# A change to a kernel

A Trainium2 kernel in Tile for eight cores. Each change is traced through the code before it is run; then its result is given, and at the end why.

## The inputs

From the reference program:

~~~python
D_MODEL = 1024
BATCH = 1
SEQ = 512
DEPTH = 1
PLE_DIM = 256
D_POOL = 512
POOL_WINDOWS = (2, 4, 8, 16)
N_POOL_GROUPS = len(POOL_WINDOWS)
POOL_GROUP = D_POOL // N_POOL_GROUPS
D_ATTN = D_MODEL - D_POOL
N_HEADS = 8
HEAD_DIM = D_ATTN // N_HEADS
MOBA_BLOCK = 256
MOBA_TOPK = 3
Q_CHUNK = 32
NUM_BUCKETS = 32
MAX_DISTANCE = 128
D_FF = 2816
CONV_WIDTH = 3
EPS = 1e-6
D_IN = D_POOL + 3 * D_ATTN
kernel_name = "hybrid_pool_moba_convffn_block"
_drawn_inputs = setup_float32
def setup_float32(seed: int = 0) -> dict:
    key = jax.random.key(0)
    ks = jax.random.split(key, 20)
    f32 = jnp.float32
    nrm = lambda k, shape, s: jax.random.normal(k, shape, f32) * s
    gain = lambda k: 1.0 + nrm(k, (DEPTH, D_MODEL), 0.05)
    return {
        "x": nrm(ks[0], (BATCH, SEQ, D_MODEL), 1.0),
        "p": nrm(ks[1], (DEPTH, BATCH, SEQ, PLE_DIM), 1.0),
        "rel_bias": nrm(ks[2], (NUM_BUCKETS, N_HEADS), 0.5),
        "g_mix_pre": gain(ks[3]),
        "g_mix_post": gain(ks[4]),
        "g_ffn_pre": gain(ks[5]),
        "g_ffn_post": gain(ks[6]),
        "w_in": nrm(ks[7], (DEPTH, D_MODEL, D_IN), D_MODEL ** -0.5),
        "w_pool": nrm(ks[8], (DEPTH, N_POOL_GROUPS, POOL_GROUP, POOL_GROUP), POOL_GROUP ** -0.5),
        "pool_scale": 1.0 + nrm(ks[9], (DEPTH, D_POOL), 0.1),
        "w_out": nrm(ks[10], (DEPTH, D_MODEL, D_MODEL), D_MODEL ** -0.5),
        "w_up": nrm(ks[11], (DEPTH, D_MODEL, 2 * D_FF), D_MODEL ** -0.5),
        "conv_w": nrm(ks[12], (DEPTH, CONV_WIDTH, D_FF), CONV_WIDTH ** -0.5),
        "conv_b": nrm(ks[13], (DEPTH, D_FF), 0.02),
        "w_down": nrm(ks[14], (DEPTH, D_FF, D_MODEL), D_FF ** -0.5),
        "w_ple": nrm(ks[15], (DEPTH, PLE_DIM, D_MODEL), PLE_DIM ** -0.5),
        "w_ple_gate": nrm(ks[16], (DEPTH, D_MODEL, D_MODEL), D_MODEL ** -0.5),
    }
def setup_float32(seed=0):
    import zlib
    import numpy as np
    out = dict(_drawn_inputs(seed))
    spreads = {}
    factors = {'conv_b': 5.198}
    for name, (base, spread) in spreads.items():
        noise = np.random.default_rng([zlib.crc32(name.encode()), seed]).standard_normal(out[name].shape)
        drawn = base * np.exp(spread * noise) if base else spread * noise
        out[name] = __import__('jax').numpy.asarray(drawn.astype(out[name].dtype))
    for name, factor in factors.items():
        out[name] = (out[name] * factor).astype(out[name].dtype)
    return out
def setup_inputs():
    return {k: jnp.asarray(v).astype(jnp.bfloat16) for k, v in setup_float32(0).items()}
~~~

## The kernel

This version passes the check below.

~~~python
import numpy as np
import ml_dtypes
import concourse.bass as bass
from concourse import mybir
BF = mybir.dt.bfloat16
F32 = mybir.dt.float32
AF = mybir.ActivationFunctionType
ALU = mybir.AluOpType
AX = mybir.AxisListType
RG = [list(range(8))]
EPS = 1e-6
NEG = -1.0e30
def input_shard_spec():
    C = ("core_a", "core_b", "hbm")
    return {
        "rel_bias": (None, C),
        "conv_w": (None, None, C),
        "conv_b": (None, C),
        "w_down": (None, C, None),
    }
def _bucket(d):
    n = np.maximum(d, 0)
    nf = np.maximum(n, 1).astype(np.float32)
    large = 16 + (np.log(nf / np.float32(16)) / np.float32(np.log(8.0)) * np.float32(16)).astype(np.int32)
    large = np.minimum(large, 31)
    return np.where(n < 16, n, large)
def _consts():
    c = np.zeros((128, 1152), np.float32)
    c[:, 0:128] = np.eye(128)
    c[:, 128:256] = np.eye(128)[::-1]
    d = 511 - np.arange(639)
    for e in range(639):
        if d[e] >= 0:
            c[_bucket(d[e : e + 1])[0], 384 + e] = 1.0
        else:
            c[32, 384 + e] = 1.0
    c[0, 1024:1088] = 1.0
    c[1, 1088:1152] = 1.0
    bands = np.zeros((4, 128, 272), np.float32)
    s = np.arange(128)[:, None]
    t = np.arange(128)[None, :]
    for g, w in enumerate((2, 4, 8, 16)):
        inw = (t >= s) & (t - s < w)
        bands[g, :, 0:128] = inw / np.minimum(t + 1, w) - (t == s)
        bands[g, :, 128:256] = inw / w - (t == s)
        t2 = np.arange(16)[None, :] + 128
        bands[g, :, 256:272] = ((t2 >= s) & (t2 - s < w)) / w
    pair = np.zeros((128, 128), np.float32)
    for p in range(128):
        pair[p, p] = pair[p, (p + 64) % 128] = 1.0 / 1024
    b = ml_dtypes.bfloat16
    return c[:, 0:256].astype(b), c[0:33, 384:1152].astype(b), bands.astype(b), pair
def kernel(tc, ins, outs):
    nc = tc.nc
    out = outs[0]
    x = ins["x"][0]
    eye_np, sel_np, bands_np, pair_np = _consts()
    eye_d = nc.inline_tensor(eye_np, name="eye_c")
    sel_d = nc.inline_tensor(sel_np, name="sel_c")
    band_d = nc.inline_tensor(bands_np, name="band_c")
    pair_d = nc.inline_tensor(pair_np, name="pair_c")
    KT = ((0, 128), (128, 128), (256, 96))
    mm = nc.tensor.matmul
    with (
        tc.sbuf_pool(name="sb", bufs=1) as pool,
        tc.sbuf_pool(name="wk", bufs=3) as wk,
        tc.psum_pool(name="ps", bufs=7) as pp,
        tc.psum_pool(name="pd", bufs=1) as pdm,
        tc.manual_schedule(),
    ):
        def ps(shape=(128, 512), dt=F32):
            return pp.tile(list(shape), dt, tag="bank", name="bank")
        def sb(shape, dt, name):
            return pool.tile(list(shape), dt, name=name)
        def after(later, earlier):
            tc.add_manual_dep(
                later.ins, earlier.ins.name,
                mybir.DependencyInfo(mybir.DependencyClass.Sync, mybir.DependencyReason.DATA),
                reason="load order",
            )
        plr = sb([128, 4, 64], BF, "plr")
        atr = sb([128, 4, 64], BF, "atr")
        hg = [sb([128, 8, 256], BF, f"hg{c}") for c in range(2)]
        CH = ((0, 256), (256, 128), (384, 128))
        yr = [sb([128, 8, w], BF, f"yr{z}") for z, (_, w) in enumerate(CH)]
        allf = [sb([128, 8, 256], BF, f"allf{q}") for q in range(2)]
        shared = [t[:] for t in (plr, atr, *hg, *yr, *allf)]
        dm = pdm.tile([128, 512], F32, name="dm")
        zz = sb([128, 640], BF, "zz")
        def keep_busy(n):
            for _ in range(n):
                mm(dm[:], lhsT=zz[:, 512:640], rhs=zz[:, 0:512], start=True, stop=True)
        ld = nc.sync.dma_start
        ldg = nc.gpsimd.dma_start
        xT = [sb([128, 8, 128], BF, f"xT{i}") for i in range(4)]
        sq = [sb([128, 8, 128], BF, f"sq{i}") for i in range(4)]
        eye = sb([128, 256], BF, "eye")
        xload = [
            nc.sync.dma_start_transpose(out=xT[i][:], in_=x[128 * i : 128 * i + 128, :]) for i in range(4)
        ]
        ident = eye[:, 0:128]
        exch = eye[:, 128:256]
        rbx = sb([33, 1], BF, "rbx")
        sel = sb([33, 768], BF, "sel")
        gpre8 = sb([8, 128], BF, "gpre8")
        nc.vector.memset(rbx[32:33, :], NEG)
        nc.scalar.dma_start(out=eye[:], in_=eye_d[:, :])
        nc.scalar.dma_start(out=gpre8[:], in_=ins["g_mix_pre"][0].rearrange("(k p) -> k p", p=128))
        nc.scalar.dma_start(out=rbx[0:32, :], in_=ins["rel_bias"][:, :])
        nc.scalar.dma_start(out=sel[:], in_=sel_d[:, :])
        win = sb([128, 8, 4, 64], BF, "win")
        wv = ins["w_in"][0].rearrange("(k p) (s c) -> s p k c", p=128, s=4)
        SLOT = (3, 0, 1, 2)
        pidg = nc.gpsimd.partition_id()
        for s in (1, 2, 3, 0):
            dma = ldg(out=win[:, :, SLOT[s], :], in_=wv[s, :, :, bass.ds(pidg * 64, 64)])
            if s == 3:
                after(dma, xload[1])
        epst = sb([128, 1], F32, "epst")
        nc.vector.memset(epst[:], EPS)
        nc.vector.memset(zz[:], 0.0)
        mhalf = sb([128, 1], F32, "mhalf")
        nc.vector.memset(mhalf[:], -0.5)
        ones = sb([128, 128], BF, "ones")
        nc.vector.memset(ones[:], 1.0 / 1024)
        st = sb([128, 8], F32, "st")
        nc.vector.memset(st[:, 7:8], 0.0)
        wpz = sb([128, 4, 4, 128], BF, "wpz")
        nc.vector.memset(wpz[:], 0.0)
        warm0 = sb([1, 1], F32, "warm0")
        nc.scalar.activation(warm0[:], epst[0:1, :], AF.Abs_reciprocal_sqrt)
        psc4 = sb([4, 128], BF, "psc4")
        cw4 = sb([4, 352], BF, "cw4")
        pairm = sb([128, 128], F32, "pairm")
        wg = sb([128, 8, 4, 64], BF, "wg")
        gpre = sb([128, 8], BF, "gpre")
        def fold(s, eng=nc.vector):
            g3 = gpre[:].unsqueeze(2).to_broadcast([128, 8, 64])
            if s == 1:
                eng.scalar_tensor_tensor(
                    out=wg[:, :, 0, :], in0=win[:, :, 0, :], scalar=0.125, in1=g3, op0=ALU.mult, op1=ALU.mult
                )
            else:
                eng.tensor_tensor(wg[:, :, SLOT[s], :], win[:, :, SLOT[s], :], g3, op=ALU.mult)
        def square(i):
            nc.vector.tensor_tensor(sq[i][:], xT[i][:], xT[i][:], op=ALU.mult)
        keep_busy(6)
        square(0)
        pw_ = ps()
        pw2 = ps()
        pt = ps()
        wvec = sb([1, 640], BF, "wvec")
        Tb = sb([128, 512], BF, "Tb")
        mm(pt[:, 0:8], lhsT=gpre8[:], rhs=ident[0:8, 0:8], start=True, stop=True)
        nc.vector.tensor_copy(gpre[:], pt[:, 0:8])
        keep_busy(1)
        def bias_tile():
            mm(pw_[0:1, 0:320], lhsT=rbx[:], rhs=sel[:, 0:320], start=True, stop=True)
            mm(pw2[0:1, 0:320], lhsT=rbx[:], rhs=sel[:, 320:640], start=True, stop=True)
            nc.scalar.copy(wvec[:, 0:320], pw_[0:1, 0:320])
            wv_done = nc.scalar.copy(wvec[:, 320:640], pw2[0:1, 0:320])
            wv_ap = wvec[:]
            nc.scalar.dma_start(
                out=Tb[:], in_=bass.AP(tensor=wv_ap.tensor, offset=wv_ap.offset, ap=[wv_ap.ap[0], [1, 128], [1, 512]])
            )
            return wv_done
        fold(0, nc.gpsimd)
        for g in range(4):
            for hh in range(2):
                p0 = 32 * g + 16 * hh
                ldg(
                    out=wpz[p0 : p0 + 16, :, g, :],
                    in_=ins["w_pool"][0, g, 64 * hh : 64 * hh + 64].rearrange("(f a) d -> a f d", a=16),
                )
        ldg(out=psc4[:], in_=ins["pool_scale"][0].rearrange("(g d) -> g d", d=128))
        ldg(out=pairm[:], in_=pair_d[:, :])
        ldg(out=cw4[0:3, :], in_=ins["conv_w"][0])
        ldg(out=cw4[3:4, :], in_=ins["conv_b"][:, :])
        pid = nc.sync.partition_id()
        band = sb([128, 272], BF, "band")
        ld(out=band[:], in_=band_d[bass.ds(pid // 2, 1), :, :].rearrange("o s c -> (o s) c"))
        psc = sb([128, 4], F32, "psc")
        cvw = sb([128, 3, 4], F32, "cvw")
        def columns():
            pt = ps()
            mm(pt[:, 12:16], lhsT=psc4[:], rhs=ident[0:4, 0:4], start=True, stop=True)
            for kt, (o, n) in enumerate(KT):
                mm(pt[0:n, 4 * kt : 4 * kt + 4], lhsT=cw4[:, o : o + n], rhs=ident[0:4, 0:4], start=True, stop=True)
            nc.vector.tensor_copy(psc[:], pt[:, 12:16])
            nc.vector.tensor_copy(cvw[:, 0:2, :], pt[:, 0:8].rearrange("p (k c) -> p k c", k=2))
            nc.vector.tensor_copy(cvw[0:96, 2, :], pt[0:96, 8:12])
        ps_qk = [ps(), ps()]
        A = [ps() for _ in range(4)]
        qT = sb([64, 512], BF, "qT")
        kT = sb([64, 512], BF, "kT")
        vu = sb([128, 4, 128], BF, "vu")
        rcb = sb([128, 4, 129], F32, "rcb")
        OT = sb([64, 8, 64], BF, "OT")
        plT = sb([64, 8, 64], BF, "plT")
        ssum = sb([128, 4], F32, "ssum")
        nmax = sb([128, 4], F32, "nmax")
        rinv = sb([128, 4], F32, "rinv")
        def mean_sq(i):
            for k in range(8):
                mm(A[i][:, 0:128], lhsT=ones[:], rhs=sq[i][:, k, :], start=(k == 0), stop=(k == 7))
            for k in range(8):
                mm(A[i][:, 128:129], lhsT=sq[i][:, k, :], rhs=ones[:, 0:1], start=(k == 0), stop=(k == 7))
        def ms_scale(i):
            nc.scalar.activation(rcb[:, i, :], A[i][:, 0:129], AF.Abs_reciprocal_sqrt, bias=epst[:])
        def project_qk(i):
            ts = slice(128 * (i % 2), 128 * (i % 2) + 128)
            for k in range(8):
                mm(
                    ps_qk[i // 2][:, ts], lhsT=wg[:, k, 0:2, :].rearrange("p s c -> p (s c)"), rhs=xT[i][:, k, :],
                    start=(k == 0), stop=(k == 7),
                )
        def evac_qk(z):
            for dst, p0 in ((kT, 64), (qT, 0)):
                nc.vector.tensor_tensor(
                    dst[:, 256 * z : 256 * z + 256].rearrange("p (i t) -> p i t", i=2),
                    ps_qk[z][p0 : p0 + 64, 0:256].rearrange("p (i t) -> p i t", i=2),
                    rcb[p0 : p0 + 64, 2 * z : 2 * z + 2, 0:128], op=ALU.mult,
                )
        def project_vu(i):
            for k in range(8):
                mm(
                    ps_vu[i // 2][:, i % 2, :], lhsT=xT[i][:, k, :],
                    rhs=wg[:, k, 2:4, :].rearrange("p s c -> p (s c)"), start=(k == 0), stop=(k == 7),
                )
        def evac_vu(z):
            nc.vector.tensor_tensor(
                vu[:, 2 * z : 2 * z + 2, :], ps_vu[z][:],
                rcb[:, 2 * z : 2 * z + 2, 128:129].to_broadcast([128, 2, 128]), op=ALU.mult,
            )
        def pooling(i):
            c0 = 128 * i
            mm(
                ps_pl[0:64, c0 : c0 + 128], lhsT=vu[:, i, 64:128],
                rhs=band[:, 0:128] if i == 0 else band[:, 128:256], start=True, stop=(i == 0),
            )
            if i:
                mm(
                    ps_pl[0:64, c0 : c0 + 16], lhsT=vu[:, i - 1, 64:128], rhs=band[:, 256:272],
                    start=False, stop=True,
                )
        S, P, PT = {}, {}, {}
        def scores(i):
            c0, n = 128 * i, 128 * i + 128
            S[i] = ps()
            mm(S[i][:, 0:n], lhsT=exch, rhs=Tb[:, 512 - n : 512], start=True, stop=False)
            mm(S[i][:, 0:n], lhsT=qT[:, c0:n], rhs=kT[:, 0:n], start=False, stop=True)
        def rowmax(i):
            n = 128 * i + 128
            nc.vector.tensor_reduce(out=nmax[:, i : i + 1], in_=S[i][:, 0:n], op=ALU.max, axis=AX.X, negate=True)
        dgi = [sb([128, 128], BF, f"dgi{i}") for i in range(4)]
        def softmax(i):
            n = 128 * i + 128
            P[i] = sb([128, 512], BF, f"P{i}")
            nc.scalar.activation(
                P[i][:, 0:n], S[i][:, 0:n], AF.Exp, bias=nmax[:, i : i + 1], accum_out=ssum[:, i : i + 1]
            )
        def norm(i):
            nc.vector.reciprocal(rinv[:, i : i + 1], ssum[:, i : i + 1])
            nc.vector.tensor_scalar(
                out=dgi[i][:], in0=ident, scalar1=rinv[:, i : i + 1], scalar2=None, op0=ALU.mult
            )
        def flip_p(i):
            ptp = ps([128, 4, 128])
            for j in range(i + 1):
                mm(ptp[:, j, :], lhsT=P[i][:, 128 * j : 128 * j + 128], rhs=dgi[i][:], start=True, stop=True)
            return ptp
        def evac_p(i, ptp, eng):
            PT[i] = sb([128, 4, 128], BF, f"PT{i}")
            eng(PT[i][:, 0 : i + 1, :], ptp[:, 0 : i + 1, :])
        def values(i):
            ps_o = ps()
            for j in range(i + 1):
                mm(ps_o[0:64, 0:128], lhsT=vu[:, j, 0:64], rhs=PT[i][:, j, :], start=(j == 0), stop=(j == i))
            return nc.vector.tensor_copy(
                OT[:, :, 16 * i : 16 * i + 16], ps_o[0:64, 0:128].rearrange("p (j s) -> p s j", s=8)
            )
        mean_sq(0)
        nc.scalar.activation(sq[1][:], xT[1][:], AF.Square)
        ms_scale(0)
        fold(1)
        mean_sq(1)
        ms_scale(1)
        wv_done = bias_tile()
        wo_p = sb([128, 4, 1024], BF, "wo_p")
        wo_a = sb([128, 4, 1024], BF, "wo_a")
        wov = ins["w_out"][0]
        woav = wov[512:1024].rearrange("(r f a) n -> f r a n", r=8, f=4)
        xo = sb([128, 512], BF, "xo")
        xov = x.rearrange("(j s) (h f) -> h j s f", s=8, h=2)
        gb = {}
        for g in range(2):
            dma = ld(
                out=wo_p[:, 2 * g : 2 * g + 2, :],
                in_=wov[256 * g : 256 * g + 256, :].rearrange("(j p) n -> p j n", p=128),
            )
            if g == 0:
                after(dma, wv_done)
        for h in range(2):
            ld(out=xo[64 * h : 64 * h + 64, :], in_=xov[h, :, bass.ds(pid, 1), :].rearrange("j s f -> (j s) f"))
        po = sb([64, 256], BF, "po")
        pov = ins["p"][0, 0].rearrange("(j s) c -> j s c", s=8)
        ld(out=po[:], in_=pov[:, bass.ds(pid, 1), :].rearrange("j s c -> (j s) c"))
        def load_gain(nm):
            gb[nm] = sb([128, 512], BF, nm + "_b")
            for h in range(2):
                ld(
                    out=gb[nm][64 * h : 64 * h + 64, :],
                    in_=ins[nm][0:1, 512 * h : 512 * h + 512].to_broadcast([64, 512]),
                )
        for f in range(4):
            ld(out=wo_a[:, f, :], in_=woav[f])
        load_gain("g_mix_post")
        load_gain("g_ffn_pre")
        square(2)
        mean_sq(2)
        ms_scale(2)
        fold(2)
        project_qk(0)
        project_qk(1)
        square(3)
        evac_qk(0)
        project_qk(2)
        mean_sq(3)
        ms_scale(3)
        nc.scalar.activation(warm0[:], epst[0:1, :], AF.Exp)
        fold(3)
        project_qk(3)
        evac_qk(1)
        ps_vu = [ps([128, 2, 128])]
        project_vu(0)
        project_vu(1)
        scores(3)
        rowmax(3)
        scores(2)
        rowmax(2)
        evac_vu(0)
        scores(1)
        scores(0)
        rowmax(1)
        rowmax(0)
        ps_vu.append(ps([128, 2, 128]))
        project_vu(2)
        project_vu(3)
        with tc.collective(replica_groups=RG, shared_outs=shared, sems=9) as cc:
            sems = list(cc.sems)
            def exchange(dst, src, **word):
                sem = sems.pop(0)
                inc = cc.remote_dma_broadcast_einops(dst, src, remote_sem=sem, **word)
                cc.wait_inc(sem, inc, acquire=[dst])
            for i in (3, 2, 1, 0):
                softmax(i)
            norm(3)
            evac_vu(1)
            norm(2)
            norm(1)
            norm(0)
            ps_pl = ps()
            for i in range(4):
                pooling(i)
            nc.scalar.copy(plT[:].rearrange("p s j -> p j s"), ps_pl[0:64, :].rearrange("p (j s) -> p j s", s=8))
            exchange(plr[:], plT[:], rearrange="R (f a) S t -> S (R a) f t", sizes={"a": 16})
            tp3 = flip_p(3)
            evac_p(3, tp3, nc.scalar.copy)
            tp2 = flip_p(2)
            evac_p(2, tp2, nc.vector.tensor_copy)
            tp1 = flip_p(1)
            evac_p(1, tp1, nc.scalar.copy)
            tp0 = flip_p(0)
            evac_p(0, tp0, nc.vector.tensor_copy)
            jk = [wk.tile([128, 512], F32, name="junk") for _ in range(2)]
            nc.scalar.activation(jk[0][:], xo[:], AF.Square, accum_out=st[:, 6:7])
            nc.scalar.activation(warm0[:], ssum[0:1, 0:1], AF.Abs_reciprocal_sqrt)
            values(3)
            values(2)
            values(1)
            last_o = values(0)
            exchange(atr[:], OT[:], rearrange="R (f a) S t -> S (R a) f t", sizes={"a": 16})
            columns()
            keep_busy(1)
            ps_mx = ps([128, 4, 64])
            for g in range(4):
                for f in range(4):
                    mm(ps_mx[:, g, :], lhsT=wpz[:, f, g, :], rhs=plr[:, f, :], start=(f == 0), stop=(f == 3))
            mxT = sb([128, 4, 64], BF, "mxT")
            nc.vector.tensor_tensor(mxT[:], ps_mx[:], psc[:].unsqueeze(2).to_broadcast([128, 4, 64]), op=ALU.mult)
            ps_y = [ps(), ps()]
            def proj_out(cb, kts):
                for kt in kts:
                    src = mxT if kt < 4 else atr
                    w = wo_p if kt < 4 else wo_a
                    for h in range(2):
                        c0 = 512 * h + 256 * cb
                        mm(
                            ps_y[cb][64 * h : 64 * h + 64, 0:256], lhsT=src[:, kt % 4, :],
                            rhs=w[:, kt % 4, c0 : c0 + 256], start=(kt == 0), stop=(kt == 7),
                        )
            xog = sb([128, 512], F32, "xog")
            nc.vector.scalar_tensor_tensor(
                out=xog[:], in0=xo[:], scalar=2.0, in1=gb["g_mix_post"][:], op0=ALU.mult, op1=ALU.mult
            )
            xg2 = sb([128, 512], BF, "xg2")
            nc.vector.tensor_tensor(xg2[:], xo[:], gb["g_ffn_pre"][:], op=ALU.mult)
            proj_out(0, range(4))
            proj_out(1, range(4))
            proj_out(0, range(4, 8))
            proj_out(1, range(4, 8))
            wup = sb([128, 8, 2, 352], BF, "wup")
            wuv = ins["w_up"][0].rearrange("(k p) (s c) -> k p s c", p=128, s=2)
            KORD = [(c, b, h) for c in range(2) for b in range(2) for h in range(2)]
            for z, (c, b, h) in enumerate(KORD):
                kk = 4 * h + 2 * c + b
                dma = ld(out=wup[:, kk, :, :], in_=wuv[kk, :, :, bass.ds(pid * 352, 352)])
                if z == 0:
                    after(dma, last_o)
            wple = sb([128, 2, 1024], BF, "wple")
            ld(out=wple[:], in_=ins["w_ple"][0].rearrange("(k p) n -> p k n", p=128))
            yg = sb([128, 512], F32, "yg")
            ygg = sb([128, 512], BF, "ygg")
            r = sb([128, 3], F32, "r")
            cs = [slice(0, 256), slice(256, 512)]
            pra, prb = ps(), ps()
            for cb in range(2):
                nc.scalar.activation(jk[0][:, cs[cb]], ps_y[cb][:, 0:256], AF.Square, accum_out=st[:, cb : cb + 1])
                nc.vector.tensor_tensor(yg[:, cs[cb]], ps_y[cb][:, 0:256], gb["g_mix_post"][:, cs[cb]], op=ALU.mult)
                mm(pra[:, 0:1], lhsT=pairm[:], rhs=st[:, cb : cb + 1], start=(cb == 0), stop=(cb == 1))
            for cb in range(2):
                nc.scalar.activation(
                    jk[0][:, cs[cb]], yg[:, cs[cb]], AF.Square, accum_out=st[:, 4 + cb : 5 + cb]
                )
                if cb == 0:
                    nc.scalar.activation(r[:, 0:1], pra[:, 0:1], AF.Abs_reciprocal_sqrt, bias=epst[:])
                nc.vector.scalar_tensor_tensor(
                    out=jk[1][:, cs[cb]], in0=yg[:, cs[cb]], scalar=1.0, in1=xog[:, cs[cb]], op0=ALU.mult,
                    op1=ALU.mult, accum_out=st[:, 2 + cb : 3 + cb],
                )
                nc.gpsimd.tensor_tensor(ygg[:, cs[cb]], yg[:, cs[cb]], gb["g_ffn_pre"][:, cs[cb]], op=ALU.mult)
            keep_busy(4)
            ptp = ps([128, 2, 64], BF)
            for k in range(2):
                nc.tensor.transpose(ptp[:, k, :], po[:, 128 * k : 128 * k + 128], ident[0:64, 0:64])
            bc = sb([128, 4], F32, "bc")
            bs = sb([128, 1], F32, "bs")
            nc.vector.scalar_tensor_tensor(
                out=bc[:, 0:2], in0=st[:, 4:6], scalar=r[:, 0:1], in1=st[:, 2:4], op0=ALU.mult, op1=ALU.add
            )
            nc.vector.scalar_tensor_tensor(
                out=bc[:, 2:4], in0=bc[:, 0:2], scalar=r[:, 0:1], in1=st[:, 6:8], op0=ALU.mult, op1=ALU.add,
                accum_out=bs[:],
            )
            mm(prb[:, 0:1], lhsT=pairm[:], rhs=bs[:], start=True, stop=True)
            nc.scalar.activation(r[:, 1:2], prb[:, 0:1], AF.Abs_reciprocal_sqrt, bias=epst[:])
            keep_busy(3)
            dg = [sb([128, 128], BF, f"dg{z}") for z in range(2)]
            nc.scalar.activation(dg[0][:], ident, AF.Copy, scale=r[:, 1:2])
            nc.vector.tensor_scalar(
                out=dg[1][:], in0=ident, scalar1=r[:, 1:2], scalar2=r[:, 0:1], op0=ALU.mult, op1=ALU.mult
            )
            hT = []
            pth = [ps([128, 2, 128]), ps([128, 2, 128])]
            for c in range(2):
                for b in range(2):
                    cc_ = slice(128 * (2 * c + b), 128 * (2 * c + b) + 128)
                    mm(pth[c][:, b, :], lhsT=xg2[:, cc_], rhs=dg[0][:], start=True, stop=False)
                    mm(pth[c][:, b, :], lhsT=ygg[:, cc_], rhs=dg[1][:], start=False, stop=True)
                hT.append(sb([128, 256], BF, f"hT{c}"))
                if c == 0:
                    nc.scalar.copy(hT[c][:], pth[c][:].rearrange("p b t -> p (b t)"))
                    nc.scalar.activation(warm0[:], epst[0:1, :], AF.Gelu_apprx_tanh)
                else:
                    nc.vector.tensor_copy(hT[c][:], pth[c][:].rearrange("p b t -> p (b t)"))
                exchange(hg[c][:], hT[c][:], repeat="R P F -> S P R F")
            pT = sb([128, 2, 64], BF, "pT")
            nc.vector.tensor_copy(pT[:], ptp[:])
            x1 = sb([128, 512], F32, "x1")
            nc.vector.scalar_tensor_tensor(
                out=x1[:], in0=yg[:], scalar=r[:, 0:1], in1=xo[:], op0=ALU.mult, op1=ALU.add
            )
            x1b = sb([128, 512], BF, "x1b")
            nc.vector.tensor_copy(x1b[:], x1[:])
            ps_p = ps()
            for k in range(2):
                for h in range(2):
                    mm(
                        ps_p[64 * h : 64 * h + 64, :], lhsT=pT[:, k, :], rhs=wple[:, k, 512 * h : 512 * h + 512],
                        start=(k == 0), stop=(k == 1),
                    )
            pwh = sb([128, 512], F32, "pwh")
            nc.scalar.activation(pwh[:], ps_p[:], AF.Copy, scale=0.5)
            keep_busy(1)
            ptx = ps([128, 4, 128], BF)
            for c in range(4):
                nc.tensor.transpose(ptx[:, c, :], x1b[:, 128 * c : 128 * c + 128], ident)
            x1T = sb([128, 4, 128], BF, "x1T")
            nc.vector.tensor_copy(x1T[:], ptx[:])
            act = []
            GV = {}
            def up(kt, s, zs):
                o, n = KT[kt]
                if (kt, s) not in GV:
                    GV[kt, s] = ps()
                for z in zs:
                    c, b, h = KORD[z]
                    m = mm(
                        GV[kt, s][0:n, :].rearrange("p (r j) -> p r j", r=8),
                        lhsT=wup[:, 4 * h + 2 * c + b, s, o : o + n],
                        rhs=hg[c][:, :, 128 * b + 64 * h : 128 * b + 64 * h + 64], start=(z == 0), stop=(z == 7),
                    )
                return m
            def conv(kt):
                o, n = KT[kt]
                G = GV[kt, 0]
                cv = wk.tile([128, 512], F32, name="cv")
                nc.scalar.activation(
                    cv[0:n, :], G[0:n, :], AF.Identity, bias=cvw[0:n, kt, 3:4], scale=cvw[0:n, kt, 2:3]
                )
                c3 = cv[:].rearrange("p (r j) -> p r j", r=8)
                g3 = G[:].rearrange("p (r j) -> p r j", r=8)
                for tap, d in ((1, 1), (0, 2)):
                    w = cvw[0:n, kt, tap : tap + 1]
                    nc.vector.scalar_tensor_tensor(
                        out=cv[0:n, 64 * d : 512], in0=G[0:n, 0 : 512 - 64 * d], scalar=w,
                        in1=cv[0:n, 64 * d : 512], op0=ALU.mult, op1=ALU.add,
                    )
                    nc.vector.scalar_tensor_tensor(
                        out=c3[0:n, 0:d, 1:64], in0=g3[0:n, 8 - d : 8, 0:63], scalar=w, in1=c3[0:n, 0:d, 1:64],
                        op0=ALU.mult, op1=ALU.add,
                    )
                ge = wk.tile([128, 512], F32, name="ge")
                nc.scalar.activation(ge[0:n, :], cv[0:n, :], AF.Gelu_apprx_tanh)
                return ge
            def gated(kt, ge):
                o, n = KT[kt]
                a_ = sb([128, 4, 8, 16], BF, f"act{kt}")
                nc.vector.tensor_tensor(
                    a_[0:n].rearrange("p i r a -> p r i a"),
                    ge[0:n, :].rearrange("p (r i a) -> p r i a", r=8, i=4),
                    GV[kt, 1][0:n, :].rearrange("p (r i a) -> p r i a", r=8, i=4), op=ALU.mult,
                )
                act.append(a_)
            up(0, 0, range(4))
            up(0, 1, range(4))
            first_c1 = up(0, 0, range(4, 8))
            up(0, 1, range(4, 8))
            ge0 = conv(0)
            gated(0, ge0)
            up(1, 0, range(8))
            ge1 = conv(1)
            up(1, 1, range(8))
            gated(1, ge1)
            up(2, 0, range(8))
            ge2 = conv(2)
            up(2, 1, range(8))
            gated(2, ge2)
            wdn = sb([128, 3, 1024], BF, "wdn")
            for kt, (o, n) in enumerate(KT):
                dma = ld(out=wdn[0:n, kt, :], in_=ins["w_down"][0, o : o + n, :])
                if kt == 0:
                    after(dma, first_c1)
            load_gain("g_ffn_post")
            wgt = sb([128, 8, 1024], BF, "wgt")
            for k in range(4):
                ld(
                    out=wgt[:, 2 * k : 2 * k + 2, :],
                    in_=ins["w_ple_gate"][0, 256 * k : 256 * k + 256, :].rearrange("(j p) n -> p j n", p=128),
                )
            D = {}
            def down(z, i, kts):
                o_, w = CH[z]
                if (z, i) not in D:
                    D[z, i] = ps([128, 2, w])
                for kt in kts:
                    n = KT[kt][1]
                    mm(
                        D[z, i][:], lhsT=act[kt][0:n, i, :, :].rearrange("p r a -> p (r a)"),
                        rhs=wdn[0:n, kt, :].rearrange("p (h c) -> p h c", h=2)[:, :, o_ : o_ + w],
                        start=(kt == 0), stop=(kt == 2),
                    )
            def ship(z, i):
                if i % 2:
                    return nc.vector.tensor_copy(ysb[z][:, :, i, :], D[z, i][:])
                return nc.scalar.copy(ysb[z][:, :, i, :], D[z, i][:])
            ysb = [sb([128, 2, 4, w], BF, f"ysb{z}") for z, (_, w) in enumerate(CH)]
            for i in range(4):
                down(0, i, (0, 1))
            for z in range(3):
                for i in range(4):
                    down(z, i, (0, 1, 2) if z else (2,))
                    ship(z, i)
                exchange(
                    yr[z][:], ysb[z][:].rearrange("p h i c -> p (h i) c"), rearrange="R (S a) j c -> S (j a) R c",
                    sizes={"a": 16},
                )
            def gate(dst, lhs, blocks, q, first, last):
                for b, bcol in enumerate(blocks):
                    for hk in range(2):
                        for h in range(2):
                            c0 = 512 * h + 256 * q
                            mm(
                                dst[64 * h : 64 * h + 64, 0:256], lhsT=lhs[:, b, 64 * hk : 64 * hk + 64],
                                rhs=wgt[:, 4 * hk + bcol, c0 : c0 + 256],
                                start=(first and b == 0 and hk == 0),
                                stop=(last and b == len(blocks) - 1 and hk == 1),
                            )
            z1 = sb([128, 2, 256], F32, "z1")
            st3 = sb([128, 4], F32, "st3")
            nc.vector.memset(st3[:, 3:4], 512 * EPS)
            yg2 = sb([128, 512], BF, "yg2")
            y2T = {}
            ps_d = {}
            BLK = ((0, 1), (2,), (3,))
            sum0 = sb([128, 256], F32, "sum0")
            def collect(z):
                o_, w = CH[z]
                if z == 0:
                    nc.vector.tensor_reduce(
                        out=sum0[:], in_=yr[0][:].rearrange("p r c -> p c r"), op=ALU.add, axis=AX.X
                    )
                    ps_d[z] = sum0
                else:
                    ps_d[z] = ps()
                    for rr in range(8):
                        mm(ps_d[z][:, 0:w], lhsT=ident, rhs=yr[z][:, rr, :], start=(rr == 0), stop=(rr == 7))
                nc.vector.tensor_tensor(
                    yg2[:, o_ : o_ + w], ps_d[z][:, 0:w], gb["g_ffn_post"][:, o_ : o_ + w], op=ALU.mult
                )
            def square3(z):
                w = CH[z][1]
                nc.scalar.activation(jk[0][:, 0:w], ps_d[z][:, 0:w], AF.Square, accum_out=st3[:, z : z + 1])
            def flip_y(z):
                n = len(BLK[z])
                ptx = ps([128, 2, 128], BF)
                for b, bcol in enumerate(BLK[z]):
                    nc.tensor.transpose(ptx[:, b, :], yg2[:, 128 * bcol : 128 * bcol + 128], ident)
                y2T[z] = sb([128, n, 128], BF, f"y2T{z}")
                nc.vector.tensor_copy(y2T[z][:], ptx[:, 0:n, :])
            def gate1(q):
                pz = ps()
                gate(pz, x1T, range(4), q, True, True)
                nc.scalar.copy(z1[:, q, :], pz[:, 0:256])
            ps_z = [ps(), ps()]
            gate1(0)
            collect(0)
            collect(1)
            square3(0)
            square3(1)
            gate1(1)
            collect(2)
            square3(2)
            flip_y(0)
            flip_y(1)
            flip_y(2)
            for z in range(3):
                for q in range(2):
                    gate(ps_z[q], y2T[z], BLK[z], q, z == 0, z == 2)
                if z == 0:
                    pr3 = ps()
                    mm(pr3[:, 0:4], lhsT=pairm[:], rhs=st3[:], start=True, stop=True)
                    m3 = sb([128, 1], F32, "m3")
                    nc.vector.tensor_reduce(out=m3[:], in_=pr3[:, 0:4], op=ALU.add, axis=AX.X)
                    nc.gpsimd.tensor_tensor(out=r[:, 2:3], in0=m3[:], in1=mhalf[:], op=ALU.pow)
            x2 = sb([128, 512], F32, "x2")
            ov = out[0].rearrange("(j r) (h q c) -> q h j r c", r=8, h=2, q=2)
            zt = sb([128, 512], F32, "zt")
            th = sb([128, 512], F32, "th")
            t3 = sb([128, 512], F32, "t3")
            fin = [sb([128, 256], BF, f"fin{q}") for q in range(2)]
            for q in range(2):
                nc.vector.scalar_tensor_tensor(
                    out=zt[:, cs[q]], in0=ps_z[q][:, 0:256], scalar=r[:, 2:3], in1=z1[:, q, :], op0=ALU.mult,
                    op1=ALU.add,
                )
                nc.scalar.activation(th[:, cs[q]], zt[:, cs[q]], AF.Tanh, scale=0.5)
            nc.vector.scalar_tensor_tensor(
                out=x2[:], in0=yg2[:], scalar=r[:, 2:3], in1=x1[:], op0=ALU.mult, op1=ALU.add
            )
            for q in range(2):
                nc.vector.scalar_tensor_tensor(
                    out=t3[:, cs[q]], in0=th[:, cs[q]], scalar=1.0, in1=pwh[:, cs[q]], op0=ALU.add, op1=ALU.mult
                )
                nc.vector.tensor_tensor(fin[q][:], t3[:, cs[q]], x2[:, cs[q]], op=ALU.add)
                exchange(allf[q][:], fin[q][:], repeat="R P F -> S P R F")
                for h in range(2):
                    (nc.scalar.dma_start if h else ld)(out=ov[q, h], in_=allf[q][64 * h : 64 * h + 64, :, :])
~~~

## The check

Each version is built for the chip and then run in the instruction-level simulator with its race detector on. The run must end, and the outputs must be finite and agree with the reference within bounds. A version can fail by a data race, a semaphore race, a deadlock, NaN or inf, wrong values, a read of memory that it has not written, or a refusal by the build. The simulator fills memory that was never written with NaN and refuses most reads of bytes that still belong to an earlier tile. Tile gives a tile its slot at its first write; tiles of one tag take their slots in the order in which the code first writes them, while other ready work may be reordered; a deadlock over slots is found when the kernel is built. The race detector takes semaphore waits and drains, with what follows from them, as order. Queue order serves between TensorE's matmuls and transposes, except in the row-tile case below; on another engine it does not order a compute instruction's write after an earlier compute instruction's read, whatever the distance. It also counts as data races, when nothing orders them, two engines on one PSUM bank and 32-partition quadrant, reads included; two matmuls from different row tiles of one tiling mode into one bank and quadrant; and two Pool instructions in which different Q7 cores both read or both write the same 16 partitions, the cores being counted from each operand's start partition. A wait on an engine's compute instruction covers its earlier compute instructions. Most reads of SBUF or PSUM bytes last written under another tensor's name are refused, padding included.

## Change 1, to the kernel above

~~~diff
--- before.py
+++ after.py
@@ -125,13 +125,17 @@
         nc.vector.memset(ones[:], 1.0 / 1024)
         st = sb([128, 8], F32, "st")
         nc.vector.memset(st[:, 7:8], 0.0)
-        wpz = sb([128, 4, 4, 128], BF, "wpz")
-        nc.vector.memset(wpz[:], 0.0)
+        wpl = sb([128, 4, 128], BF, "wpl")
         warm0 = sb([1, 1], F32, "warm0")
         nc.scalar.activation(warm0[:], epst[0:1, :], AF.Abs_reciprocal_sqrt)
         psc4 = sb([4, 128], BF, "psc4")
         cw4 = sb([4, 352], BF, "cw4")
         pairm = sb([128, 128], F32, "pairm")
+        ldg(out=psc4[:], in_=ins["pool_scale"][0].rearrange("(g d) -> g d", d=128))
+        ldg(out=cw4[0:3, :], in_=ins["conv_w"][0])
+        ldg(out=cw4[3:4, :], in_=ins["conv_b"][:, :])
+        ldg(out=wpl[:], in_=ins["w_pool"][0].rearrange("g (p f) d -> (g p) f d", f=4))
+        ldg(out=pairm[:], in_=pair_d[:, :])
         wg = sb([128, 8, 4, 64], BF, "wg")
         gpre = sb([128, 8], BF, "gpre")
         def fold(s, eng=nc.vector):
@@ -165,30 +169,18 @@
             )
             return wv_done
         fold(0, nc.gpsimd)
-        for g in range(4):
-            for hh in range(2):
-                p0 = 32 * g + 16 * hh
-                ldg(
-                    out=wpz[p0 : p0 + 16, :, g, :],
-                    in_=ins["w_pool"][0, g, 64 * hh : 64 * hh + 64].rearrange("(f a) d -> a f d", a=16),
-                )
-        ldg(out=psc4[:], in_=ins["pool_scale"][0].rearrange("(g d) -> g d", d=128))
-        ldg(out=pairm[:], in_=pair_d[:, :])
-        ldg(out=cw4[0:3, :], in_=ins["conv_w"][0])
-        ldg(out=cw4[3:4, :], in_=ins["conv_b"][:, :])
         pid = nc.sync.partition_id()
         band = sb([128, 272], BF, "band")
         ld(out=band[:], in_=band_d[bass.ds(pid // 2, 1), :, :].rearrange("o s c -> (o s) c"))
         psc = sb([128, 4], F32, "psc")
         cvw = sb([128, 3, 4], F32, "cvw")
         def columns():
-            pt = ps()
-            mm(pt[:, 12:16], lhsT=psc4[:], rhs=ident[0:4, 0:4], start=True, stop=True)
+            mm(pt[:, 28:32], lhsT=psc4[:], rhs=ident[0:4, 0:4], start=True, stop=True)
             for kt, (o, n) in enumerate(KT):
-                mm(pt[0:n, 4 * kt : 4 * kt + 4], lhsT=cw4[:, o : o + n], rhs=ident[0:4, 0:4], start=True, stop=True)
-            nc.vector.tensor_copy(psc[:], pt[:, 12:16])
-            nc.vector.tensor_copy(cvw[:, 0:2, :], pt[:, 0:8].rearrange("p (k c) -> p k c", k=2))
-            nc.vector.tensor_copy(cvw[0:96, 2, :], pt[0:96, 8:12])
+                mm(pt[0:n, 16 + 4 * kt : 20 + 4 * kt], lhsT=cw4[:, o : o + n], rhs=ident[0:4, 0:4], start=True, stop=True)
+            nc.vector.tensor_copy(psc[:], pt[:, 28:32])
+            nc.vector.tensor_copy(cvw[:, 0:2, :], pt[:, 16:24].rearrange("p (k c) -> p k c", k=2))
+            nc.vector.tensor_copy(cvw[0:96, 2, :], pt[0:96, 24:28])
         ps_qk = [ps(), ps()]
         A = [ps() for _ in range(4)]
         qT = sb([64, 512], BF, "qT")
@@ -225,7 +217,7 @@
             for k in range(8):
                 mm(
                     ps_vu[i // 2][:, i % 2, :], lhsT=xT[i][:, k, :],
-                    rhs=wg[:, k, 2:4, :].rearrange("p s c -> p (s c)"), start=(k == 0), stop=(k == 7),
+                    rhs=wg[:, k, 2:4, :].rearrange("p s (a f) -> p s f a", f=4), start=(k == 0), stop=(k == 7),
                 )
         def evac_vu(z):
             nc.vector.tensor_tensor(
@@ -289,15 +281,12 @@
         wo_p = sb([128, 4, 1024], BF, "wo_p")
         wo_a = sb([128, 4, 1024], BF, "wo_a")
         wov = ins["w_out"][0]
-        woav = wov[512:1024].rearrange("(r f a) n -> f r a n", r=8, f=4)
+        woav = wov[512:1024].rearrange("(p f) n -> p f n", f=4)
         xo = sb([128, 512], BF, "xo")
         xov = x.rearrange("(j s) (h f) -> h j s f", s=8, h=2)
         gb = {}
-        for g in range(2):
-            dma = ld(
-                out=wo_p[:, 2 * g : 2 * g + 2, :],
-                in_=wov[256 * g : 256 * g + 256, :].rearrange("(j p) n -> p j n", p=128),
-            )
+        for g in range(4):
+            dma = ld(out=wo_p[:, g, :], in_=wov[128 * g : 128 * g + 128, :])
             if g == 0:
                 after(dma, wv_done)
         for h in range(2):
@@ -313,7 +302,7 @@
                     in_=ins[nm][0:1, 512 * h : 512 * h + 512].to_broadcast([64, 512]),
                 )
         for f in range(4):
-            ld(out=wo_a[:, f, :], in_=woav[f])
+            ld(out=wo_a[:, f, :], in_=woav[:, f, :])
         load_gain("g_mix_post")
         load_gain("g_ffn_pre")
         square(2)
@@ -329,6 +318,7 @@
         ms_scale(3)
         nc.scalar.activation(warm0[:], epst[0:1, :], AF.Exp)
         fold(3)
+        columns()
         project_qk(3)
         evac_qk(1)
         ps_vu = [ps([128, 2, 128])]
@@ -360,8 +350,11 @@
             norm(1)
             norm(0)
             ps_pl = ps()
-            for i in range(4):
-                pooling(i)
+            pooling(0)
+            pooling(1)
+            keep_busy(1)
+            pooling(2)
+            pooling(3)
             nc.scalar.copy(plT[:].rearrange("p s j -> p j s"), ps_pl[0:64, :].rearrange("p (j s) -> p j s", s=8))
             exchange(plr[:], plT[:], rearrange="R (f a) S t -> S (R a) f t", sizes={"a": 16})
             tp3 = flip_p(3)
@@ -372,6 +365,7 @@
             evac_p(1, tp1, nc.scalar.copy)
             tp0 = flip_p(0)
             evac_p(0, tp0, nc.vector.tensor_copy)
+            keep_busy(1)
             jk = [wk.tile([128, 512], F32, name="junk") for _ in range(2)]
             nc.scalar.activation(jk[0][:], xo[:], AF.Square, accum_out=st[:, 6:7])
             nc.scalar.activation(warm0[:], ssum[0:1, 0:1], AF.Abs_reciprocal_sqrt)
@@ -379,15 +373,13 @@
             values(2)
             values(1)
             last_o = values(0)
-            exchange(atr[:], OT[:], rearrange="R (f a) S t -> S (R a) f t", sizes={"a": 16})
-            columns()
-            keep_busy(1)
             ps_mx = ps([128, 4, 64])
             for g in range(4):
                 for f in range(4):
-                    mm(ps_mx[:, g, :], lhsT=wpz[:, f, g, :], rhs=plr[:, f, :], start=(f == 0), stop=(f == 3))
+                    mm(ps_mx[:, g, :], lhsT=wpl[32 * g : 32 * g + 32, f, :], rhs=plr[32 * g : 32 * g + 32, f, :], start=(f == 0), stop=(f == 3))
             mxT = sb([128, 4, 64], BF, "mxT")
             nc.vector.tensor_tensor(mxT[:], ps_mx[:], psc[:].unsqueeze(2).to_broadcast([128, 4, 64]), op=ALU.mult)
+            exchange(atr[:], OT[:], rearrange="R (f a) S t -> S (R a) f t", sizes={"a": 16})
             ps_y = [ps(), ps()]
             def proj_out(cb, kts):
                 for kt in kts:
@@ -405,6 +397,7 @@
             )
             xg2 = sb([128, 512], BF, "xg2")
             nc.vector.tensor_tensor(xg2[:], xo[:], gb["g_ffn_pre"][:], op=ALU.mult)
+            keep_busy(1)
             proj_out(0, range(4))
             proj_out(1, range(4))
             proj_out(0, range(4, 8))
@@ -428,6 +421,7 @@
                 nc.scalar.activation(jk[0][:, cs[cb]], ps_y[cb][:, 0:256], AF.Square, accum_out=st[:, cb : cb + 1])
                 nc.vector.tensor_tensor(yg[:, cs[cb]], ps_y[cb][:, 0:256], gb["g_mix_post"][:, cs[cb]], op=ALU.mult)
                 mm(pra[:, 0:1], lhsT=pairm[:], rhs=st[:, cb : cb + 1], start=(cb == 0), stop=(cb == 1))
+                keep_busy(2 if cb == 0 else 0)
             for cb in range(2):
                 nc.scalar.activation(
                     jk[0][:, cs[cb]], yg[:, cs[cb]], AF.Square, accum_out=st[:, 4 + cb : 5 + cb]
@@ -439,10 +433,10 @@
                     op1=ALU.mult, accum_out=st[:, 2 + cb : 3 + cb],
                 )
                 nc.gpsimd.tensor_tensor(ygg[:, cs[cb]], yg[:, cs[cb]], gb["g_ffn_pre"][:, cs[cb]], op=ALU.mult)
-            keep_busy(4)
             ptp = ps([128, 2, 64], BF)
             for k in range(2):
                 nc.tensor.transpose(ptp[:, k, :], po[:, 128 * k : 128 * k + 128], ident[0:64, 0:64])
+            keep_busy(3)
             bc = sb([128, 4], F32, "bc")
             bs = sb([128, 1], F32, "bs")
             nc.vector.scalar_tensor_tensor(
@@ -454,7 +448,7 @@
             )
             mm(prb[:, 0:1], lhsT=pairm[:], rhs=bs[:], start=True, stop=True)
             nc.scalar.activation(r[:, 1:2], prb[:, 0:1], AF.Abs_reciprocal_sqrt, bias=epst[:])
-            keep_busy(3)
+            keep_busy(2)
             dg = [sb([128, 128], BF, f"dg{z}") for z in range(2)]
             nc.scalar.activation(dg[0][:], ident, AF.Copy, scale=r[:, 1:2])
             nc.vector.tensor_scalar(
~~~

### Trace

1. The hunks, in order.
 - Hunk 1: `wpz` [128,4,4,128] and its memset go. `wpl` [128,4,128] arrives, and five `ldg` loads (psc4, cw4 twice, wpl, pairm) move ahead of the folds.
 - Hunk 2: the eight `wpz` loads and the old positions of those loads go. `columns()` drops its own `ps()` and uses the outer `pt`, columns 16 to 31.
 - Hunk 3: `project_vu` permutes the weight columns with "p s (a f) -> p s f a".
 - Hunks 4 and 5: `woav` becomes "(p f) n -> p f n", `wo_p` loads in four parts, and `wo_a` loads from `woav[:, f, :]`.
 - Hunk 6: `columns()` is called after `fold(3)`.
 - Hunk 7: a `keep_busy(1)` goes between poolings.
 - Hunks 8 and 9: another `keep_busy(1)`. The pooling-mix matmul contracts 32 partitions, `wpl[32 * g : 32 * g + 32, f, :]` against `plr[32 * g : 32 * g + 32, f, :]`, into `ps_mx[:, g, :]`. The `atr` exchange moves below `mxT`.
 - The remaining hunks move or add `keep_busy` calls, which touch bank `dm`.

2. Loads. Does `wpl` get every byte before its read? `ins["w_pool"][0].rearrange("g (p f) d -> (g p) f d", f=4)` has 4 x 32 = 128 rows of f=4 by d=128. The g stride is 128 x 128 = 16384 elements and the p stride is 512, so 32 x 512 = 16384 and (g p) merges into one step. All [128,4,128] elements are written, under the name `wpl`. `psc4` takes four rows, and `cw4` takes rows 0:3 and 3:4, as before. SBUF shrinks from 4096 to 1024 bytes per partition here. This closes at the load itself.

3. `columns()` and the long-lived `pt`. Can holding `pt` starve tag "bank", which has 7 slots? The first writes run: pt, A[0], A[1], pw_, pw2, A[2], ps_qk[0]. That is seven. The eighth, ps_qk[1] in `project_qk(2)`, takes a slot freed by an earlier tile: A[0] is last read by `ms_scale(0)`. A[3] in `mean_sq(3)` can take A[1]'s, after `ms_scale(1)`. Neither needs `pt`. `columns()` then uses `pt` with no new slot, and ps_vu[0] can use the slot of pw_ or pw2, whose readers are the copies in `bias_tile`. No cycle appears, and the line `nc.vector.tensor_copy(cvw[0:96, 2, :], pt[0:96, 24:28])` ends the use of `pt`.

4. Values in `columns()`. For kt=0,1,2 the columns are 16:20, 20:24 and 24:28, and psc uses 28:32. The reads are 28:32, 16:24 as (k=2, c=4), and 24:28 on 96 partitions. They agree. Each matmul has start=True over disjoint columns and accumulates nothing, so cleared bits do not matter. The operands all start at partition 0 with K=4 (K=8 for `gpre8`), so they share one row tile. The earlier read of columns 0:8 by VectorE is a cross-engine access to the same bank, which Tile serialises by tracking the tensor. The name `pt` inside `columns` resolves to the only outer `pt = ps()`; `ptp`, `ptx` and `pth` are other names. Closed.

5. Channel order. After hunk 3, position f*16+a of a core's 64 columns holds original channel 4a+f, for v (slot 2) and pooling u (slot 3) alike. The exchange "R (f a) S t -> S (R a) f t" puts it at partition 16R+a, index f, so the global channel is 64R+4a+f = 4p+f with p = 16R+a.
 - First: p=0, f=0 gives channel 0. Middle: p=37, f=2 gives channel 150, which is group 1 row 22; `wpl` partition 37 is g=1, p'=5, row 4*5+2 = 22. Last: p=127, f=3 gives 511.
 - `woav` "(p f) n" gives row 4p+f of the attention half, as needed.
 - Group g fills partitions 32g to 32g+31, so the 32-row contraction sums exactly the right 128 channels over four f.
 - Each core's pooling window is set by pid // 2 and channel order inside 64 does not enter `band`. The arithmetic is right.

6. Operand form in `project_vu`. The moving operand is now [128,2,4,16] with steps (64,1,4), three free dims, against an output of [128,128]. The element count is 128 on each side and the stream order is s,f,a. Whether the builder insists on equal shapes is not shown by the printed lines; a small doubt remains, and the verdict does not lean on it.

7. The moved `atr` exchange. `sems.pop(0)` still gives the first semaphore to plr and the second to atr. The pooling mix waits for plr from all cores, and each core sends plT before reaching that wait, so no core waits on an atr send in order to send plT. `OT` is written by `values(0..3)` before the exchange. `proj_out(0, range(4, 8))` reads `atr` after it. No cycle.

8. The pooling mix. The loop, in order:
 - g=0, f=0..3: rows 0:32, output `ps_mx[:, 0, :]`, columns 0:64, start at f=0, stop at f=3.
 - g=1: rows 32:64, columns 64:128.
 - g=2: rows 64:96, columns 128:192.
 - g=3: rows 96:128, columns 192:256.
 Are the four starts legal? 0, 32, 64 and 96 are the row positions allowed for K=32. M=128, so each output spans partitions 0 to 127, four quadrants. The tile is 4 x 64 fp32 = 1024 bytes, so all four g live in one 2 KiB bank.

9. Does anything order g=0, f=3 against g=1, f=0? The operands' start partition picks the row tile, so these run in row tiles 0 and 32 of the same 32-row mode. The Trainium skill's PSUM page says different row tiles may not access the same PSUM bank at the same time, that software must synchronise them, and that two such writes into one bank and quadrant raise the collision error even at disjoint columns. Its TensorE page has matmuls of distinct row groups starting about 4 ns apart, so they overlap. In the code no other engine's instruction stands between the matmuls: the only reader, `nc.vector.tensor_tensor(mxT[:], ps_mx[:], ...)`, follows all sixteen. Tile gives two TensorE instructions queue order only, and queue order does not serve across row tiles. The check counts exactly this pair.
 - Before the change, `wpz[:, f, g, :]` was 128 partitions of zero-padded weights, one full row tile for all g. That is what the removed memset provided.
 - The pair g=0/g=1 therefore conflicts on every schedule, as do g=1/g=2 and g=2/g=3.

10. Other spots. The `keep_busy` matmuls write only `dm`, with full K=128, so between the pra start and stop they touch another bank and leave its bits alone. `keep_busy(0)` is empty. `keep_busy(1)` between poolings lies outside any open accumulation pair, since `pooling(1)` closes with stop. The `ptp` transposes both read `po` at partition 0 with K=64, one row tile. Nothing further.

11. Weighing. The layout, slots and exchange order hold by steps 2 to 7. The remaining shape doubt of step 6 would be met at the build, but nothing printed shows a refusal. The certain fault is step 9: matmuls from row tiles 0, 32, 64 and 96 write one bank and the same quadrants of `ps_mx` with no semaphore between them. The forecast is a data race on PSUM, reported in the pooling mix.

Verdict before the run: it fails with a data race (chance of passing: 4 in 100).

### Result

The version failed with a data race.

~~~text
concourse.bass_interp.WorkerRaceCondition: Worker process crashed during simulation: 1 (exit code 1), 2 (exit code 1), 3 (exit code 1), 4 (exit code 1), 5 (exit code 1), 6 (exit code 1), 7 (exit code 1), 8 (exit code 1)
Worker 1 raised bass_rust.PsumBankConflict: PSUM bank conflict (core 0): PE WRITE(bank_482) and the earlier PE WRITE(bank_482) both use PSUM bank 4, partitions 0-31, and nothing orders them: the earlier instruction is PE instruction #366 and engine PE is only synchronized with PE instructions through #336. PSUM collision: two Tensor Engine matmuls from different row tiles (stationary operands at SBUF partitions 0 and 32, tiling mode 32x128) write the same PSUM bank quadrant (partitions 0-127 and 0-127) without ordering. The PE array runs different row tiles of one tiling mode concurrently; on  [cut]
Prior Instruction I-486 :  PE Matmult out=[dt.float32@bank_482_set:[[256, 128], [1, 64]]] in=[dt.bfloat16@plr_108_set+192:[[256, 32], [1, 64]], dt.bfloat16@wpl_156_set+384:[[512, 32], [1, 128]]] start_tensor_calc=False stop_tensor_calc=True tile_size=(32, 128) tile_position=(0, 0) ldweights=False  layer=timed_kernel
Current Instruction I-487 :  PE Matmult out=[dt.float32@bank_482_set+64:[[256, 128], [1, 64]]] in=[dt.bfloat16@plr_108_set+8192:[[256, 32], [1, 64]], dt.bfloat16@wpl_156_set+16384:[[512, 32], [1, 128]]] start_tensor_calc=True stop_tensor_calc=False tile_size=(32, 128) tile_position=(32, 0) ldweights=False  layer=timed_kernel
Prior Instruction Traceback:
File "kernel.py", line 379, in kernel
mm(ps_mx[:, g, :], lhsT=wpl[32 * g : 32 * g + 32, f, :], rhs=plr[32 * g : 32 * g + 32, f, :], start=(f == 0), stop=(f == 3))
~~~

## Trying a fix

Step 9 found this fault. I-486 (g=0, tile position (0, 0)) and I-487 (g=1, tile position (32, 0)) both write bank_482, which is `ps_mx`; the PE is synchronized only through #336, not #366. Each row tile needs its own PSUM tile.

~~~diff
--- before.py
+++ after.py
@@ -374,10 +374,13 @@
             values(1)
             last_o = values(0)
-            ps_mx = ps([128, 4, 64])
+            ps_mx = [ps() for _ in range(4)]
+            mxT = sb([128, 4, 64], BF, "mxT")
             for g in range(4):
                 for f in range(4):
-                    mm(ps_mx[:, g, :], lhsT=wpl[32 * g : 32 * g + 32, f, :], rhs=plr[32 * g : 32 * g + 32, f, :], start=(f == 0), stop=(f == 3))
-            mxT = sb([128, 4, 64], BF, "mxT")
-            nc.vector.tensor_tensor(mxT[:], ps_mx[:], psc[:].unsqueeze(2).to_broadcast([128, 4, 64]), op=ALU.mult)
+                    mm(ps_mx[g][:, 0:64], lhsT=wpl[32 * g : 32 * g + 32, f, :], rhs=plr[32 * g : 32 * g + 32, f, :], start=(f == 0), stop=(f == 3))
+            for g in range(4):
+                nc.vector.tensor_scalar(
+                    out=mxT[:, g, :], in0=ps_mx[g][:, 0:64], scalar1=psc[:, g : g + 1], scalar2=None, op0=ALU.mult
+                )
             exchange(atr[:], OT[:], rearrange="R (f a) S t -> S (R a) f t", sizes={"a": 16})
             ps_y = [ps(), ps()]
~~~

Each row tile now writes its own bank, and within a bank the four `f` matmuls share a row tile, where queue order serves. A reused slot waits for its earlier readers. Every earlier bank tile has had its last use by then, so four new tiles plus the two of `ps_y` fit in seven slots. The per-partition scale gives the same products. What remains is a fault later in the change that the first one hid. Chance of passing: 88 in 100.

The patched version passed the check.

The pass bears out that giving each row tile its own PSUM tile cures the fault; the patched version was not run on a chip. The 32-row contraction and the single `wpl` load stay. Given up are the single `ps_mx` tile and single scaling multiply: there are now four bank tiles and four VectorE operations. The matmuls gain no ordering among themselves. No other printed place needs the same repair.

## Why change 1 failed

The Trainium skill's PSUM page decides the case: different row tiles must not access one PSUM bank at the same time, and software must order them. Disjoint columns do not excuse the writes.

Before the change, `wpz[:, f, g, :]` contracted all 128 partitions, with zeros outside the group's rows, so queue order sufficed.

On a chip the shared bank is exposed to the same fault: for two such writes the page measured error 1004 at four or more fp32 columns per matmul, and these write 64.

The trace in hindsight. Steps 8 and 9 reached the right cause, and step 3's order of first writes matches the code. Two steps are inexact. Step 1 says the remaining hunks "move or add `keep_busy` calls", but the last two also shorten them: `keep_busy(4)` becomes a later `keep_busy(3)`, and `keep_busy(3)` becomes `keep_busy(2)`. Step 9 credits the PSUM page with the error for two row tiles "even at disjoint columns"; the page gives its disjoint-column measurement for pairs of different engines, and for row tiles it bars the whole bank, which leads to the same verdict. Step 6's shape doubt is settled: simulation began, and the patched version keeps that line and passes.

To carry over. When matmul contractions are sliced to 32 or 64 partitions at different starts, check whether slices of one tiling mode write one PSUM bank and quadrant: they are different row tiles, and queue order does not separate them.
